# Earlier load and earlier folding of the rotary query weights in the first stage

A Trainium2 kernel in Tile, reviewed for correctness before it was run.

## The reference

~~~python
import math
import jax, jax.numpy as jnp
from jax import lax
import numpy as np
D_MODEL = 1024
BATCH = 1
SEQ = 1024
DEPTH = 1
DEC_BATCH = 1
DEC_SEQ = 1024
PAST_LEN = 128
D_MIX = D_MODEL
MLA_HEADS = 4
NOPE_DIM = 128
ROPE_DIM = 64
V_DIM = 128
QK_DIM = NOPE_DIM + ROPE_DIM
Q_LORA = 256
KV_LORA = 128
ROPE_THETA = 10000.0
Q_BLOCK = 128
MLA_WIDTH = MLA_HEADS * V_DIM
FOURIER_WIDTH = D_MIX - MLA_WIDTH
F_GROUPS = 8
F_GROUP_DIM = FOURIER_WIDTH // F_GROUPS
D_IN = Q_LORA + KV_LORA + ROPE_DIM + FOURIER_WIDTH
D_FF = int(math.ceil(8 * D_MODEL / 3 / 256) * 256)
N_MOD = 6
EPS = 1e-6
kernel_name = "hybrid_mla_fnet_adaln_encoder"
def rmsnorm(x, g):
    xf = x.astype(jnp.float32)
    y = xf * lax.rsqrt(jnp.mean(xf * xf, axis=-1, keepdims=True) + EPS)
    return (y * g.astype(jnp.float32)).astype(x.dtype)
def rope_tables(seq):
    pos = jnp.arange(seq, dtype=jnp.float32)
    inv = 1.0 / (ROPE_THETA ** (jnp.arange(0, ROPE_DIM, 2, dtype=jnp.float32) / ROPE_DIM))
    ang = pos[:, None] * inv[None, :]
    return jnp.cos(ang), jnp.sin(ang)
def apply_rope(x, cos, sin):
    half = ROPE_DIM // 2
    xf = x.astype(jnp.float32)
    x1, x2 = xf[..., :half], xf[..., half:]
    out = jnp.concatenate([x1 * cos - x2 * sin, x2 * cos + x1 * sin], axis=-1)
    return out.astype(x.dtype)
def mla_group(q_lat, kv_lat, k_pe, g_q_lat, w_uq, g_kv_lat, w_ukv):
    b, s, _ = q_lat.shape
    cos, sin = rope_tables(s)
    q = (rmsnorm(q_lat, g_q_lat) @ w_uq).reshape(b, s, MLA_HEADS, QK_DIM)
    q_nope, q_pe = q[..., :NOPE_DIM], q[..., NOPE_DIM:]
    q_pe = apply_rope(q_pe, cos[:, None, :], sin[:, None, :])
    kv = (rmsnorm(kv_lat, g_kv_lat) @ w_ukv).reshape(b, s, MLA_HEADS, NOPE_DIM + V_DIM)
    k_nope, v = kv[..., :NOPE_DIM], kv[..., NOPE_DIM:]
    k_pe = apply_rope(k_pe, cos, sin)
    scale = 1.0 / math.sqrt(QK_DIM)
    nb = s // Q_BLOCK
    qn = q_nope.reshape(b, nb, Q_BLOCK, MLA_HEADS, NOPE_DIM).transpose(1, 0, 2, 3, 4)
    qp = q_pe.reshape(b, nb, Q_BLOCK, MLA_HEADS, ROPE_DIM).transpose(1, 0, 2, 3, 4)
    def attend(args):
        qn_b, qp_b = args
        sc = (jnp.einsum('bqhd,bkhd->bhqk', qn_b, k_nope)
              + jnp.einsum('bqhr,bkr->bhqk', qp_b, k_pe)).astype(jnp.float32) * scale
        p = jax.nn.softmax(sc, axis=-1).astype(v.dtype)
        return jnp.einsum('bhqk,bkhd->bqhd', p, v)
    o = lax.map(attend, (qn, qp))
    return o.transpose(1, 0, 2, 3, 4).reshape(b, s, MLA_WIDTH)
def fourier_group(f_in, w_four):
    b, s, _ = f_in.shape
    f = f_in.reshape(b, s, F_GROUPS, F_GROUP_DIM).astype(jnp.float32)
    fr = jnp.real(jnp.fft.fft2(f, axes=(1, 3), norm='ortho')).astype(f_in.dtype)
    out = jnp.einsum('bsgc,gcd->bsgd', fr, w_four)
    return out.reshape(b, s, FOURIER_WIDTH)
def layer(x, c, w_ada, b_ada, g_mix, w_in, g_q_lat, w_uq, g_kv_lat, w_ukv, w_four,
          w_out, g_ffn, w_gate, w_up, w_down):
    mod = jax.nn.silu(c) @ w_ada + b_ada
    sh1, sc1, ga1, sh2, sc2, ga2 = [m[:, None, :] for m in jnp.split(mod, N_MOD, axis=-1)]
    h = rmsnorm(x, g_mix) * (1.0 + sc1) + sh1
    z = h @ w_in
    o1 = Q_LORA
    o2 = o1 + KV_LORA
    o3 = o2 + ROPE_DIM
    q_lat, kv_lat, k_pe, f_in = z[..., :o1], z[..., o1:o2], z[..., o2:o3], z[..., o3:]
    y_mla = mla_group(q_lat, kv_lat, k_pe, g_q_lat, w_uq, g_kv_lat, w_ukv)
    y_four = fourier_group(f_in, w_four)
    mix = jnp.concatenate([y_mla, y_four], axis=-1) @ w_out
    x = x + ga1 * mix
    h2 = rmsnorm(x, g_ffn) * (1.0 + sc2) + sh2
    ffn = (jax.nn.silu(h2 @ w_gate) * (h2 @ w_up)) @ w_down
    return x + ga2 * ffn
def setup_inputs(seed: int = 0) -> dict:
    key = jax.random.key(seed)
    ks = jax.random.split(key, 24)
    f32 = jnp.float32
    def nrm(k, shape, fan_in, mult=1.0):
        return jax.random.normal(k, shape, f32) * (mult * fan_in ** -0.5)
    def gain(k, shape):
        return 1.0 + 0.05 * jax.random.normal(k, shape, f32)
    return {
        "x_prompt": jax.random.normal(ks[0], (BATCH, SEQ, D_MODEL), f32),
        "x_sample": jax.random.normal(ks[1], (DEC_BATCH, DEC_SEQ, D_MODEL), f32),
        "c_prompt": jax.random.normal(ks[2], (BATCH, D_MODEL), f32),
        "c_sample": jax.random.normal(ks[3], (DEC_BATCH, D_MODEL), f32),
        "w_ada": nrm(ks[4], (DEPTH, D_MODEL, N_MOD * D_MODEL), D_MODEL, 0.5),
        "b_ada": 0.02 * jax.random.normal(ks[5], (DEPTH, N_MOD * D_MODEL), f32),
        "g_mix": gain(ks[6], (DEPTH, D_MODEL)),
        "w_in": nrm(ks[7], (DEPTH, D_MODEL, D_IN), D_MODEL),
        "g_q_lat": gain(ks[8], (DEPTH, Q_LORA)),
        "w_uq": nrm(ks[9], (DEPTH, Q_LORA, MLA_HEADS * QK_DIM), Q_LORA),
        "g_kv_lat": gain(ks[10], (DEPTH, KV_LORA)),
        "w_ukv": nrm(ks[11], (DEPTH, KV_LORA, MLA_HEADS * (NOPE_DIM + V_DIM)), KV_LORA),
        "w_four": nrm(ks[12], (DEPTH, F_GROUPS, F_GROUP_DIM, F_GROUP_DIM), F_GROUP_DIM),
        "w_out": nrm(ks[13], (DEPTH, D_MIX, D_MODEL), D_MIX),
        "g_ffn": gain(ks[14], (DEPTH, D_MODEL)),
        "w_gate": nrm(ks[15], (DEPTH, D_MODEL, D_FF), D_MODEL),
        "w_up": nrm(ks[16], (DEPTH, D_MODEL, D_FF), D_MODEL),
        "w_down": nrm(ks[17], (DEPTH, D_FF, D_MODEL), D_FF),
        "g_final": gain(ks[18], (D_MODEL,)),
    }
def reference(x_prompt, x_sample, c_prompt, c_sample, w_ada, b_ada, g_mix, w_in, g_q_lat,
              w_uq, g_kv_lat, w_ukv, w_four, w_out, g_ffn, w_gate, w_up, w_down, g_final):
    def trunk(x, c):
        for l in range(DEPTH):
            x = layer(x, c, w_ada[l], b_ada[l], g_mix[l], w_in[l], g_q_lat[l], w_uq[l],
                      g_kv_lat[l], w_ukv[l], w_four[l], w_out[l], g_ffn[l], w_gate[l],
                      w_up[l], w_down[l])
        return rmsnorm(x, g_final)
    y_prompt = trunk(x_prompt, c_prompt)
    y_sample = trunk(x_sample, c_sample)
    return (y_prompt, y_sample)
_drawn_inputs = setup_inputs
def setup_inputs(seed=0):
    import zlib
    import numpy as np
    out = dict(_drawn_inputs(seed))
    spreads = {}
    factors = {'b_ada': 2.799,
     'g_mix': 6.41,
     'g_q_lat': 8.0,
     'w_uq': 3.144,
     'g_kv_lat': 8.0,
     'g_ffn': 3.898}
    for name, (base, spread) in spreads.items():
        noise = np.random.default_rng([zlib.crc32(name.encode()), seed]).standard_normal(out[name].shape)
        drawn = base * np.exp(spread * noise) if base else spread * noise
        out[name] = __import__('jax').numpy.asarray(drawn.astype(out[name].dtype))
    for name, factor in factors.items():
        out[name] = (out[name] * factor).astype(out[name].dtype)
    return out
~~~

## The kernel before

This version passed the check below.

Parts that the change does not touch are left out, as marked.

~~~python
import functools
import math
from contextlib import ExitStack
import numpy as np
import concourse.bass as bass
import concourse.tile as tile
from concourse import mybir
from concourse.masks import make_identity
from concourse._compat import with_exitstack
F32 = mybir.dt.float32
F32R = mybir.dt.float32r
BF16 = mybir.dt.bfloat16
AF = mybir.ActivationFunctionType
ALU = mybir.AluOpType
AX = mybir.AxisListType
PSUM = bass.MemoryType.PSUM
DRAM = bass.MemoryType.DRAM
P = 128
D = 1024
N = 1024
NC = D // P
HEADS = 4
NOPE = 128
ROPE = 64
VD = 128
QL = 256
KVL = 128
DZ = QL + KVL + ROPE
G = 8
GD = 64
NOUT = 6
VALS = 18
FF = 2816
NF = FF // P
EPS = 1e-6
SCALE = 1.0 / math.sqrt(NOPE + ROPE)
NCOS = 256
NNYQ = 24
NZC = NCOS + NNYQ
NZS = 256
NCS = NZC + NZS
NY2 = 2 * NNYQ
ZOW = 4
NTE = 258
NT = 514
@with_exitstack
def hybrid_encoder_kernel(ctx: ExitStack, tc: tile.TileContext, a: dict):
# ... lines 48 to 54 left out
    def first(early, late):
        tc.add_manual_dep(late, early.name, mybir.DependencyInfo(mybir.DependencyClass.NoSync, mybir.DependencyReason.DATA),
                          reason="order")
    def behind():
        st = ExitStack()
        st.enter_context(tc.issue_after(here["a"]))
        st.enter_context(tc.issue_after(here["v"]))
        return st
    def mm3(out, lh, ll, rh, rl, first, last, cont=False):
        nc.tensor.matmul(out, lh, rh, start=first, stop=False, skip_group_check=cont)
        nc.tensor.matmul(out, lh, rl, start=False, stop=False, skip_group_check=cont)
        nc.tensor.matmul(out, ll, rh, start=False, stop=last, skip_group_check=cont)
    const = ctx.enter_context(tc.tile_pool(name="const", bufs=1))
    tiny = ctx.enter_context(tc.tile_pool(name="tiny", bufs=4))
    dram = ctx.enter_context(tc.tile_pool(name="dram", bufs=1, space=DRAM))
    ident = const.tile([P, P], F32, name="ident")
    make_identity(nc, ident)
    identr = const.tile([P, P], F32R, name="identr")
    nc.vector.tensor_copy(identr, ident)
    mhalf = const.tile([P, 2], F32, name="mhalf")
    nc.gpsimd.memset(mhalf, -0.5)
    cmask = const.tile([P, 8], F32, name="cmask")
    const.tile([P, 8], F32, name="phase")
    nc.sync.dma_start(cmask, a["cmask"])
    def rstd(ms, n, rest=None):
        v = tiny.tile([P, 2], F32, name="rs_v")[:, :n]
        y = tiny.tile([P, 2], F32, name="rs_y")[:, :n]
        w = tiny.tile([P, 2], F32, name="rs_w")[:, :n]
        r = tiny.tile([P, 2], F32, name="rs_r")[:, :n]
# ... lines 84 to 93 left out
    s1 = [const.tile([P, NC], F32, name=f"s1_{s}") for s in range(2)]
    sh1 = [const.tile([P, NC], F32, name=f"sh1_{s}") for s in range(2)]
    s2 = [const.tile([P, NC], F32, name=f"s2_{s}") for s in range(2)]
    sh2 = [const.tile([P, NC], F32, name=f"sh2_{s}") for s in range(2)]
    ga_d = dram.tile([P, 512], F32, name="ga_d")
    sc_d = dram.tile([P, NC, 32], F32, name="sc_d")
    wq_d = dram.tile([P, 2, 768], F32, name="wq_d")
    wo_d = dram.tile([P, 4, D], F32, name="wo_d")
    wm_d = [dram.tile([P, 4, D], F32, name=f"wm_d{s}") for s in range(2)]
    wn_d = dram.tile([NY2, D], F32, name="wn_d")
    hc_d = [dram.tile([P, 4, 4, 512], F32, name=f"hc_d{s}") for s in range(2)]
    lat_d = [[dram.tile([P, 4, N], F32, name=f"lat_d{s}{i}") for i in range(2)] for s in range(2)]
    ckv_d = [[dram.tile([P, 8, KVL], F32, name=f"ckv_d{s}{i}") for i in range(2)] for s in range(2)]
    fo_d = [dram.tile([N, D], F32, name=f"fo_d{s}") for s in range(2)]
    x2_d = [dram.tile([N, D], F32, name=f"x2_d{s}") for s in range(2)]
    s_d = [dram.tile([7, NF // 2, P, 512], F32, name=f"s_d{s}") for s in range(2)]
    t_d = dram.tile([4, NF // 2, P, 512], F32, name="t_d")
    h2_d = [dram.tile([P, NC, N], F32, name=f"h2_d{s}") for s in range(2)]
# ... lines 112 to 133 left out
    zp = zpool.enter_context(tc.tile_pool(name="zp", bufs=1, side="right", reuse_waits="tile"))
    zc = [zp.tile([P, 4, NZC], F32, name=f"zc{s}") for s in range(2)]
    zs = [zp.tile([P, 4, NZS], F32, name=f"zs{s}") for s in range(2)]
    zo = [zp.tile([ZOW, NZC], F32, name="zo"), zp.tile([1, NZC], F32, name="zo1")]
    with ExitStack() as st:
        p1b = st.enter_context(ExitStack())
        w2 = p1b.enter_context(tc.tile_pool(name="p1b", bufs=1, side="right", reuse_waits="tile"))
        w = st.enter_context(tc.tile_pool(name="p1", bufs=1, reuse_waits="tile"))
        pp = st.enter_context(tc.tile_pool(name="p1_ps", bufs=8, space=PSUM, reuse_waits="tile"))
        def bank():
            return pp.tile([P, 512], F32, tag="b", name="bank")
        def xtile():
            return w2.tile([P, D], F32, tag="x", name="xt", bufs=4)
        def stile(name):
            return w.tile([P, 512], F32, tag="sk", name=name, bufs=3)
        wuqT = w.tile([P, HEADS, QL], F32, tag="hh0", name="wuqT")
        wq = w.tile([P, 2, 768], F32, tag="hl1", name="wq")
        w.tile([P, 40], F32, name="phase_wz")
        wz_h = w.tile([P, NC, DZ], F32R, name="wz_h")
        wz_l = w.tile([P, NC, DZ], F32R, name="wz_l")
        wcs_h = w.tile([P, NC, NCS], F32R, name="wcs_h")
        wcs_l = w.tile([P, NC, NCS], F32R, name="wcs_l")
        ropec = w.tile([P, 8, ROPE], F32, name="ropec")
        ropes = w.tile([P, 8, ROPE], F32, name="ropes")
        c2 = w.tile([P, P], F32, name="c2")
        lw = w.tile([P, 4, P], F32, name="lw")
        zoc = [w.tile([P, NC, ZOW], F32R, name=f"zoc{i}") for i in range(2)]
        cT = w.tile([P, NC, 2], F32, name="cT")
        scT = w.tile([P, NC, 32], F32, name="scT")
        bT = w.tile([P, 48], F32, name="bT")
        gT = w.tile([P, 2, NC], F32, name="gT")
# ... lines 165 to 169 left out
        def wada_tile():
            return w2.tile([P, 4, 512], F32, tag="wada", name="wada", bufs=2)
# ... lines 172 to 188 left out
        def fold_loads():
            wukT = w.tile([P, HEADS, KVL], F32, tag="lh", name="wukT", bufs=2)
            nc.sync.dma_start(wukT, a["wukT"])
            nc.sync.dma_start(wuqT, a["wuqT"])
            gkvr = w.tile([P, KVL], F32, tag="t1", name="gkvr", bufs=2)
            nc.sync.dma_start(gkvr, a["gkvr"].partition_broadcast(P))
            gq = w.tile([P, 3], F32, name="gq")
            nc.sync.dma_start(gq, a["gq"])
            return wukT, gkvr, gq
        def fold_q(wukT, gkvr, gq):
            for h in range(HEADS):
                ps = bank().rearrange("p (a b) -> p a b", a=4)
                for c in range(2):
                    nc.tensor.matmul(ps[:, c, :], wuqT[:, h, c * P : (c + 1) * P], wukT[:, h, :], start=True, stop=True)
                    nc.vector.scalar_tensor_tensor(
                        out=wq[:, c, h * P : (h + 1) * P], in0=ps[:, c, :], scalar=gq[:, c : c + 1], in1=gkvr,
                        op0=ALU.mult, op1=ALU.mult)
        def wo_load(i, t):
            nc.sync.dma_start(t, a["w_out"][2 * i * P : 2 * (i + 1) * P, :].rearrange("(b p) n -> p b n", p=P))
            return t
        def fold_out(h, wo2, wuvT, gq):
            for g in range(2):
                gs = slice(512 * g, 512 * g + 512)
                ps = bank()
                nc.tensor.matmul(ps, wuvT[:, h, :], wo2[:, h % 2, gs], start=True, stop=True)
                so = stile("so")
                nc.vector.tensor_scalar(out=so, in0=ps, scalar1=gq[:, 2:3], scalar2=None, op0=ALU.mult)
                nc.sync.dma_start(wo_d[:, h, gs], so)
        def fold_pe(wpe, gq):
            for c in range(2):
                nc.vector.tensor_scalar(
                    out=wq[:, c, 512:768], in0=wpe[:, c, :], scalar1=gq[:, c : c + 1], scalar2=None, op0=ALU.mult)
            nc.sync.dma_start(wq_d, wq)
        def small_weights():
            w4 = w.tile([P, 4, 2, GD], F32, tag="gah0", name="w4")
# ... lines 224 to 230 left out
        def extras():
            cols1 = [(2 * D, D), (5 * D, D)]
            wo2 = wo_load(1, wada_tile().rearrange("p a b -> p (a b)").rearrange("p (a b) -> p a b", a=2))
            yield
            fold_out(2, wo2, wuvT, gq)
            wt = mod_load(0, cols1, wada_tile())
            yield
            fold_out(3, wo2, wuvT, gq)
            yield
            wo4 = []
            for c in range(NC):
# ... lines 242 to 249 left out
                yield
            with behind():
                small_weights()
            mr = mod_row(1)
# ... lines 254 to 257 left out
            for g in range(2):
                gs = slice(512 * g, 512 * g + 512)
                ga = [w.tile([P, 512], F32, tag=f"gah{s}", name="gah") for s in range(2)]
# ... lines 261 to 308 left out
        def norm(k):
            if ("x", k) not in st1:
                x_load(k)
            ms = tiny.tile([P, 2], F32, name="ms")
            xt = st1["x", k]
            for u in range(2):
                t = xt[u]
                jk = w.tile([P, D], BF16, tag="junk", name="junk", bufs=1)
# ... lines 317 to 320 left out
        def flip(k, g):
            s, j = pairs[k]
            if g == 0:
                st1["hf", k] = w2.tile([P, NC, 2, P], F32, tag="hf", name="hf", bufs=1)
                st1["hh", k] = w.tile([P, NC, 2, P], F32R, tag=f"hh{k % 2}", name="hh")
                st1["hl", k] = w.tile([P, NC, 2, P], F32R, tag=f"hl{k % 2}", name="hl")
# ... lines 327 to 341 left out
        def evenodd(k, i):
            hf = st1["hf", k] if i == 0 else st1.pop(("hf", k))
            f = w.tile([P, NC, P], F32, tag="eo", name="eo", bufs=1)
            fh = w.tile([P, NC, P], F32R, tag=f"eoh{i}", name="eoh", bufs=1)
            fl = w.tile([P, NC, P], F32R, tag=f"eol{i}", name="eol", bufs=1)
# ... lines 347 to 351 left out
        def zproj(k, u):
# ... lines 353 to 358 left out
            jk = w.tile([P, D], BF16, tag="junk", name="junk", bufs=1)
            mz = tiny.tile([P, 2], F32, name="mz")
            nc.scalar.activation(jk[:, :QL], pz[:, :QL], AF.Square, scale=1.0 / 16.0, accum_out=mz[:, 0:1])
            here["sq"] = nc.scalar.activation(jk[:, QL : QL + KVL], pz[:, QL : QL + KVL], AF.Square,
                                              scale=1.0 / math.sqrt(KVL), accum_out=mz[:, 1:2]).ins
            rz = rstd(mz, 2)
            sk = stile("lat")
            kp = pz[:, QL + KVL : DZ]
            t1 = w.tile([P, 2 * ROPE], F32, tag="t1", name="t1", bufs=2)
# ... lines 368 to 375 left out
            kv = w.tile([P, 2, KVL], F32R, tag="kv", name="kv", bufs=2)
# ... lines 377 to 380 left out
        def latents(k, u):
# ... lines 382 to 387 left out
            lh = w.tile([P, 512], F32R, tag="lh", name="lh", bufs=2)
            ll = w.tile([P, 512], F32R, tag="ll", name="ll", bufs=2)
            split(lh, ll, pl)
            for i, t in enumerate((lh, ll)):
                nc.sync.dma_start(lat_d[s][i][:, :, ti * P : ti * P + P], rd(t).rearrange("p (a b) -> p a b", a=4))
        def fourier_in(k, i):
# ... lines 394 to 423 left out
        def wide(tag, shape=(P, 4, 512)):
            return (w2 if tag == "hf" else w).tile(list(shape), F32, tag=tag, name="wide")
# ... lines 426 to 428 left out
        def wf_load(q):
            t = w.tile([P, 4, 256], F32, tag=("eoh0", "eol0", "eoh1", "eol1")[q], name="wf", bufs=1)
            nc.sync.dma_start(t, a["wfT"][:, :, 256 * q : 256 * q + 256])
            return t
        fq = fold_loads()
        gq = fq[2]
        nc.sync.dma_start(c2, a["c2"])
        ch = {0: chunk(0), 1: chunk(1), 2: chunk(2, "hh1"), 3: chunk(3, "hl0")}
# ... lines 437 to 453 left out
            prep_wcs(i, wf[i // 2])
        mod_mm(0, 4, ch[4])
        ch[7] = chunk(7)
        wz1 = wz_load(4, wide("hh1", (P, 4 * 512)))
        for i in range(4, 8):
            prep_wcs(i, wf[i // 2])
        mod_mm(0, 5, ch[5])
        nc.sync.dma_start(ropec, a["ropec"])
        nc.sync.dma_start(ropes, a["ropes"])
        x_load(1)
        wuvT = w.tile([P, HEADS, KVL], F32, tag="gah1", name="wuvT")
        nc.sync.dma_start(wuvT, a["wuvT"])
        wo2 = wo_load(0, wada_tile().rearrange("p a b -> p (a b)").rearrange("p (a b) -> p a b", a=2))
        wpe = w.tile([P, 2, HEADS * ROPE], F32, tag="lh", name="wpe", bufs=2)
        nc.sync.dma_start(wpe, a["wpe"])
        mod_mm(0, 6, ch[6])
        wz_split(0, wz0)
        mod_mm(0, 7, ch[7])
        mod_vecs(mod_row(0), bank, bT, gT, 0, 0, s1, sh1)
        for g in range(2):
            flip(0, g)
        with behind():
            wz_split(4, wz1)
        for g in range(2, 4):
            flip(0, g)
        evenodd(0, 0)
        zproj(0, 0)
        norm(1)
        evenodd(0, 1)
        nk = len(pairs)
        more = extras()
        def pair(k, also=None):
            if k + 2 < nk:
                x_load(k + 2)
            if also is not None:
                also(0)
            if k > 0:
                zproj(k, 0)
            if also is not None:
                with tc.issue_after(here["sq"]):
                    also(1)
            if 0 < k < nk - 1:
                flip(k + 1, 0)
                flip(k + 1, 1)
            next(more, None)
            zproj(k, 1)
            if k == 0:
                fold_out(0, wo2, wuvT, gq)
                flip(k + 1, 0)
                flip(k + 1, 1)
                fold_out(1, wo2, wuvT, gq)
                with tc.issue_after(here["sq"]):
                    fold_pe(wpe, gq)
            if k < nk - 1:
                latents(k, 0)
            if k + 1 < nk:
                flip(k + 1, 2)
                flip(k + 1, 3)
            if k + 2 < nk:
                norm(k + 2)
            next(more, None)
            fourier_in(k, 0)
            if k > 0:
# ... lines 517 to 532 left out
        wr = P2.enter_context(tc.tile_pool(name="praw", bufs=1, side="right", reuse_waits="tile"))
        tb = [[None] * 2, [None] * 2]
        zh = {}
        def zsplit(s):
            z = [[wr.tile([P, 4, NCOS], F32R, tag=f"z{k}{i}", name=f"zh{k}{i}", bufs=1) for i in range(2)]
                 for k in range(2)]
            od = [wr.tile([P, NCOS], F32R, tag=f"zo{i}", name=f"zod{i}", bufs=1) for i in range(2)]
# ... lines 540 to 549 left out
        def raw_tile(name):
            return wr.tile([P, NT], F32, tag="raw", name=name, bufs=5)
# ... lines 552 to 559 left out
        tb[0] = [wr.tile([P, 2, NT], F32R, name=f"tb0{i}") for i in range(2)]
        tm = wr.tile([P, NTE], F32R, name="tm")
        pair(nk - 1, zpart)
        with tc.issue_after(here["sq"]):
            for c in range(2):
                split(tb[0][0][:, c, :], tb[0][1][:, c, :], raws[0, c])
            nc.scalar.copy(tm, raws[2, 0][:, :NTE])
    S = {}
    def add_x(i):
# ... lines 569 to 571 left out
        pc = tiny.tile([P, 1], F32, name="pc")
        place = nc.gpsimd.tensor_tensor(out=pc, in0=S["rr"], in1=S["rr"], op=ALU.add).ins
        with tc.issue_after(place):
            nc.gpsimd.dma_start(fo_d[s][bs, gs], xs[s][bs, gs], accum_op=ALU.add)
    def half(name):
        return e.tile([P, 512], F32, tag="hv", name=name, bufs=2)
    def load_seq(s, lat):
        ckv = [e.tile([P, 8, KVL], F32R, tag=f"ckv{i}", name=f"ckv{i}", bufs=1) for i in range(2)]
# ... lines 580 to 584 left out
    def load_q(s, b):
        ql = [e.tile([P, 2, 256], F32R, tag=f"ql{i}", name=f"ql{i}", bufs=2) for i in range(2)]
# ... lines 587 to 589 left out
    def sk_tile():
        return e.tile([P, HEADS, P], F32R, tag="sk", name="qsk", bufs=2)
    def qp_tile():
        return e.tile([P, HEADS, P], F32R, tag="qp", name="qp", bufs=4)
    def qa_tiles():
        return [e.tile([P, 256], F32R, tag=f"qa{i}", name=f"qa{i}", bufs=3) for i in range(2)]
    def rope_q(s, b, u, bankf):
# ... lines 597 to 600 left out
        for c in range(2):
            mm3(pq[:, :256], ql[0][:, c, us], ql[1][:, c, us], wq_h[:, c, 512:], wq_l[:, c, 512:], c == 0, c == 1)
        pv = pq[:, :256].rearrange("p (h r) -> p h r", h=HEADS)
        t1 = half("qt1").rearrange("p (k h r) -> p k h r", k=2, h=HEADS)
        cb = rc[:, ti : ti + 1, :].broadcast_to([P, HEADS, ROPE])
        sb = rs[:, ti : ti + 1, :].broadcast_to([P, HEADS, ROPE])
        nc.vector.tensor_tensor(out=t1[:, 0], in0=pv, in1=cb, op=ALU.mult)
        nc.vector.tensor_tensor(out=t1[:, 1, :, :32], in0=pv[:, :, 32:], in1=sb[:, :, :32], op=ALU.mult)
# ... lines 609 to 614 left out
    def rope_flip(s, b, u, pt):
        sk = S.pop(("sk", s, b, u))
        for h in range(HEADS):
            nc.tensor.transpose(pt[:, h, :], sk[:, h, :], identr)
        qp = qp_tile()
# ... lines 620 to 630 left out
    def stage3_loads():
        wq_h = e.tile([P, 2, 768], F32R, name="wq_h")
        wq_l = e.tile([P, 2, 768], F32R, name="wq_l")
        half("hv")
        rc = e.tile([P, 8, ROPE], F32, name="rc")
        rs = e.tile([P, 8, ROPE], F32, name="rs")
        lat = [e.tile([P, 2, N], F32R, tag=f"lat0{i}", name=f"lat0{i}") for i in range(2)]
        sk_tile()
        load_q(0, 0)
        for c in range(2):
            wqr = e.tile([P, 768], F32, tag=f"ckv{c}", name="wqr", bufs=1)
# ... lines 642 to 649 left out
    with ExitStack() as st:
        early = st.enter_context(ExitStack())
        wa = early.enter_context(tc.tile_pool(name="p2a", bufs=1, reuse_waits="tile"))
        w = st.enter_context(tc.tile_pool(name="p2", bufs=1, side="right", reuse_waits="tile"))
        pp = st.enter_context(tc.tile_pool(name="p2_ps", bufs=8, space=PSUM, reuse_waits="tile"))
        def bank2():
            return pp.tile([P, 512], F32, tag="b", name="bank")
        wms = {}
        zn = [wa.tile([P, 4, NY2], F32R, name=f"zn{i}") for i in range(2)]
        zno = [wa.tile([P, NY2], F32R, name=f"zno{i}") for i in range(2)]
        An = [w.tile([P, 2, 2], F32R, name=f"An{i}") for i in range(2)]
        nyn = w.tile([P, 2], F32R, name="nyn")
        nyt = w.tile([P, 512], F32R, name="ny")
# ... lines 663 to 673 left out
        def dft(s):
            z, od = zh.pop(s)
            A = [w.tile([P, 2, 512], F32R, tag=f"A{i}", name=f"A{i}", bufs=1) for i in range(2)]
            B = [w.tile([P, 2, 512], F32R, tag=f"B{i}", name=f"B{i}", bufs=1) for i in range(2)]
# ... lines 678 to 701 left out
            def nyq_out():
                m = NY2
                ah = w.tile([P, 512], F32R, tag="ed0", name="nyh", bufs=3)
                al = w.tile([P, 512], F32, tag="ed1", name="nyl", bufs=3)
                bh = tiny.tile([P, 2], F32R, tag="pc", name="nybh")
                bl = tiny.tile([P, 2], F32, tag="pc", name="nybl")
# ... lines 708 to 734 left out
        def prep_wm(s, g):
            gs = slice(512 * g, 512 * g + 512)
            wm = [w.tile([P, 4, 512], F32R, tag=f"wm{g}{i}", name=f"wm{g}{i}", bufs=1) for i in range(2)]
# ... lines 738 to 746 left out
            wn = w.tile([P, 512], F32R, tag=f"wn{g}", name="wn", bufs=1)
            wnr = w.tile([P, 512], F32, tag="wnr", name="wnr", bufs=1)
            wnh = w.tile([P, 512], F32R, tag="wnh", name="wnh", bufs=1)
# ... lines 750 to 756 left out
        def fourier_out(s, ABn, j, g):
# ... lines 758 to 767 left out
            ea = w.tile([P, 512], F32, tag="ea", name="ea", bufs=3)
            nc.scalar.copy(ea, pa)
            ed = [w.tile([P, 512], F32, tag=f"ed{u}", name="ed", bufs=3) for u in range(2)]
# ... lines 771 to 780 left out
        tb[1] = [wa.tile([P, 2, 512], F32R, name=f"tb1{i}") for i in range(2)]
# ... lines 782 to 790 left out
        scT = wa.tile([P, NC, 32], F32, name="scT2")
        nc.sync.dma_start(scT, sc_d)
        bT = wa.tile([P, 48], F32, name="bT2")
        nc.sync.dma_start(bT, a["bT"])
        gT = wa.tile([P, 2, NC], F32, name="gT2")
# ... lines 796 to 806 left out
        def mod2_load(c):
            chunks[c] = wa.tile([P, 4, 512], F32, tag="wada2", name="wada2", bufs=4)
# ... lines 809 to 811 left out
        for s in range(2):
            for n in range(8):
# ... lines 814 to 818 left out
                if s == 1 and n == 7:
                    for u in range(2):
                        rope_flip(0, 0, u, pp.tile([P, 512], F32R, tag="b", name="pqt").rearrange("p (a b) -> p a b", a=4))
# ... lines 822 to 829 left out
                if s == 1 and n == 0:
# ... lines 831 to 833 left out
                    e = E3.enter_context(tc.tile_pool(name="p3e", bufs=1, side="left", reuse_waits="tile"))
                    wq_h, wq_l, rc, rs = stage3_loads()
                    with tc.issue_after(here["a"]):
                        nc.scalar.activation(tiny.tile([P, 1], F32, tag="pc", name="warm"), cmask[:, 0:1], AF.Exp)
            if s == 0:
                mr = wa.tile([P, 512], F32, name="modrow2")
# ... lines 840 to 845 left out
    tl = tail.enter_context(tc.tile_pool(name="p4", bufs=1, side="right", reuse_waits="tile"))
    tl_ps = tail.enter_context(tc.tile_pool(name="p4_ps", bufs=1, space=PSUM, side="right", reuse_waits="tile"))
    wv = [tl.tile([P, HEADS, D], F32R, tag=f"wv{i}", name=f"wv{i}") for i in range(2)]
    def gbank():
        return tl_ps.tile([P, 512], F32, tag="g", name="gb", bufs=2)
    def tbank(name, dt=F32):
        return tl_ps.tile([P, 4, P], dt, tag="t", name=name, bufs=2)
    def out_load(s, b, u):
        r0 = (2 * b + u) * P
        x2 = tl.tile([P, D], F32, tag="x2", name="x2", bufs=2)
        nc.sync.dma_start(x2, fo_d[s][r0 : r0 + P, :])
        S["x2", s, b, u] = x2
    def out_proj(s, b, u, g):
# ... lines 859 to 861 left out
        pm = gbank()
        for h in range(HEADS):
            mm3(pm, o[0][:, h, us], o[1][:, h, us], wv[0][:, h, gs], wv[1][:, h, gs], h == 0, h == HEADS - 1)
        here["v"] = nc.vector.tensor_tensor(out=x2[:, gs], in0=x2[:, gs], in1=pm, op=ALU.add).ins
    def norm2(s, b, u, pool, later=False):
# ... lines 867 to 869 left out
        ms = tiny.tile([P, 2], F32, name="ms2")
        xn = pool.tile([P, D], F32, tag="xn", name="xn", bufs=1)
        sq = nc.scalar.activation(xn, x2, AF.Square, scale=1.0 / 32.0, accum_out=ms[:, 0:1]).ins
        r = rstd(ms[:, 0:1], 1)
        S["xn", s, b, u] = xn
        def scale():
            here["n"] = sq, nc.vector.tensor_scalar(out=xn, in0=x2, scalar1=r[:, 0:1], scalar2=None, op0=ALU.mult).ins
        if later:
            S["scale"] = scale
        else:
            scale()
    def flip_h(s, b, u):
        r0 = (2 * b + u) * P
        xn = S.pop(("xn", s, b, u))
        for g in range(2):
            ht = tl.tile([P, 4, P], F32, tag="ht", name="ht", bufs=2)
# ... lines 886 to 903 left out
    with ExitStack() as st:
        w = st.enter_context(tc.tile_pool(name="p3", bufs=1, side="right", reuse_waits="tile"))
        pp = st.enter_context(tc.tile_pool(name="p3_ps", bufs=1, space=PSUM, reuse_waits="tile"))
        st.enter_context(E3)
        def scores(s, b, h, u):
# ... lines 909 to 911 left out
            ps = pp.tile([P, N], F32, tag="s", name="ps_s", bufs=2)
# ... lines 913 to 920 left out
            mx = tiny.tile([P, 1], F32, name="mx")
            nb = tiny.tile([P, 1], F32, name="nb")
            sm = tiny.tile([P, 1], F32, name="sm")
            rr = tiny.tile([P, 1], F32, name="rr")
            nc.vector.tensor_reduce(out=mx, in_=ps, axis=AX.X, op=ALU.max)
            here["nb"] = nc.vector.tensor_scalar(out=nb, in0=mx, scalar1=-SCALE, scalar2=None, op0=ALU.mult).ins
            p = w.tile([P, N], F32, tag="p", name="p", bufs=3)
# ... lines 928 to 932 left out
        def flip_p(s, b, h, u):
            p = S.pop(("p", s, b, h, u))
            if h % 2 == 0 and u == 0:
                S["pt", s, b, h // 2] = [[w.tile([P, 4, 4, P], F32R, tag=f"pt{k}{g}", name=f"pt{k}{g}", bufs=1) for k in range(2)]
# ... lines 937 to 944 left out
        def values(s, b, q):
            ckv = S[s][1]
            pts = S.pop(("pt", s, b, q))
            if q == 0:
                S["o", s, b] = [tl.tile([P, HEADS, 256], F32R, tag=f"o{i}", name=f"o{i}b{s}{b}", bufs=3) for i in range(2)]
# ... lines 950 to 954 left out
            split(o[0], o[1], po)
        items = [(s, b, h, u) for s in range(2) for b in range(4) for h in range(HEADS) for u in range(2)]
        nit = len(items)
        def gate_half(s, g):
            S["ga"] = e.tile([P, 512], F32, tag="gah", name="gah")
            nc.sync.dma_start(S["ga"], ga_d[32 * g + s, :].partition_broadcast(P))
        def comb_h(s, c):
            A = e.tile([P, 4, 512], F32, tag="lat00", name="hca")
            B = e.tile([P, 4, 512], F32, tag="lat01", name="hcb")
            for i in range(2):
                nc.sync.dma_start(A[:, 2 * i : 2 * i + 2, :], h2_d[s][:, c + 4 * i, :].rearrange("p (a b) -> p a b", a=2))
            a11, a21, a12, a22 = (A[:, i, :] for i in range(4))
            with tc.issue_after(here["p"]):
                add(B[:, 0, :], a21, a22, nc.gpsimd)
                sub(B[:, 1, :], B[:, 0, :], a11, nc.gpsimd)
# ... lines 970 to 972 left out
        def wv_load(s, g):
            gs = slice(512 * g, 512 * g + 512)
            raw4 = (w if s == 0 else e).tile([P, 4, 512], F32, tag=f"lat{1 - s}{g}", name="wvr4")
            for h in range(HEADS):
                raw = raw4[:, h, :]
                nc.sync.dma_start(raw, wo_d[:, h, gs])
                nc.gpsimd.tensor_tensor(out=raw, in0=raw, in1=S["ga"], op=ALU.mult)
                S["wv", h, g] = raw
        def wv_split(i):
            h, g = i % 4, i // 4
            gs = slice(512 * g, 512 * g + 512)
            with tc.issue_after(here["nb"]), tc.issue_after(here["exp"]):
                split(wv[0][:, h, gs], wv[1][:, h, gs], S.pop(("wv", h, g)))
        todo = {k: [] for k in range(nit)}
# ... lines 987 to 1000 left out
        for k in range(nit + 4):
# ... lines 1002 to 1008 left out
            if k < nit:
                s, b, h, u = items[k]
                scores(s, b, h, u)
                if "scale" in S:
                    with tc.issue_after(here["nb"]):
                        S.pop("scale")()
                if k == nit - 1:
                    with tc.issue_after(here["exp"]):
                        nc.scalar.activation(tiny.tile([P, 1], F32, tag="pc", name="warm"), cmask[:, 0:1], AF.Silu)
                nxt = items[k + 8 - k % 8] if k + 8 - k % 8 < nit else None
                i = k % 8
                if nxt is not None:
                    if i == 0:
                        load_q(*nxt[:2])
                    if i == 3 and nxt[1] == 0:
                        load_seq(nxt[0], [w.tile([P, 2, N], F32R, tag=f"lat1{i}", name=f"lat1{i}") for i in range(2)])
# ... lines 1025 to 1043 left out
    with ExitStack() as st:
        w = st.enter_context(tc.tile_pool(name="p5", bufs=1, reuse_waits="tile"))
        HK = (0, 5, 1, 6, 4, 3, 2)
        HSRC = {0: (0, 0), 1: (4, 0), 3: (4, 1), 4: 0, 5: 1, 6: 2, 2: 3}
        HSTAGE = (("H20", "H21", "H30", "H31", "H20", "H21", "X0"), ("H20", "H21", "H30", "H31", "H30", "H20", None))
        def quad(tag, dt=F32):
            return w.tile([P, 4, 512], dt, tag=tag, name=tag, bufs=1)
        def prep_h(H, s, n):
# ... lines 1052 to 1067 left out
            for i in range(ahead):
                load(i)
                if s == 0 and i == 0:
                    S["rgu"] = w.tile([P, 2, 1024], F32, tag="X0", name="rgu0", bufs=1)
# ... lines 1072 to 1089 left out
        def x3_load():
            X1 = quad("X1").rearrange("p a b -> p (a b)")
            for u in range(2):
                xn = X1[:, D * u : D * u + D]
                x2 = tl.tile([P, D], F32, tag="o0", name="x3", bufs=3) if u == 0 else xn
# ... lines 1095 to 1105 left out
        def norm3(u, jk=None):
            x2 = S.pop(("x2", 1, 3, u))
            nc.gpsimd.dma_start(x2_d[1][(6 + u) * P : (7 + u) * P, :], x2)
            ms = tiny.tile([P, 2], F32, name="ms2")
            if jk is None:
                jk = tl.tile([P, D], BF16, tag="ht", name="jk", bufs=2)
# ... lines 1112 to 1132 left out
        H = {}
        xb = tail.enter_context(tc.tile_pool(name="p4x", bufs=1, side="right", reuse_waits="tile"))
# ... lines 1135 to 1137 left out
        after_a, after_v = S.pop("tail")
        with tc.issue_after(after_a), tc.issue_after(after_v):
            next(prep)
            next(prep)
# ... lines 1142 to 1145 left out
            first(here["a"], S.pop(("tail", 7)))
        with tc.issue_after(S.pop(("tail", 4))):
            w0 = sums_w([r[:, 0, :512], r[:, 0, 512:], r[:, 1, :512], r[:, 1, 512:]], lambda i: wc[:, i, :], nc.vector)
            first(here["s"], S["tail", 3])
            with tc.issue_after(S.pop(("tail", 3))):
                next(prep)
                next(prep)
# ... lines 1153 to 1155 left out
        def prep_step(n):
            with tc.issue_after(here["v"]):
                for _ in range(n):
                    next(prep, None)
        for n in range(4):
# ... lines 1161 to 1163 left out
            if n == 2:
                fw = [tl.tile([P, 2, 512], F32R, tag=f"o{i}", name=f"fw{i}", bufs=3) for i in range(2)]
# ... lines 1166 to 1175 left out
        w5 = st.enter_context(tc.tile_pool(name="p5b", bufs=1, side="right", reuse_waits="tile"))
        pp = st.enter_context(tc.tile_pool(name="p5_ps", bufs=8, space=PSUM, reuse_waits="tile"))
        def bank():
            return pp.tile([P, 512], F32, tag="b", name="bank")
        def val():
            return w5.tile([P, 512], F32, tag="v", name="val", bufs=VALS)
        def hl(v):
            h = w5.tile([P, 512], F32R, tag="wh", name="wh", bufs=8)
            if "gf" not in S:
                S["gf"] = w5.tile([P, D], F32, name="gf")
                w5.tile([P, 2, 512], F32, tag="ga", name="tdb", bufs=1)
            l = w5.tile([P, 512], F32R, tag="wl", name="wl", bufs=8)
# ... lines 1188 to 1192 left out
        for s in range(2):
            def combos(n, first=False):
# ... lines 1195 to 1200 left out
                r = w.tile([P, 2, 1024], F32, tag=f"X{n % 2}", name="rgu", bufs=1)
# ... lines 1202 to 1215 left out
            def down_combos(f):
                wd_ = a["w_down"]
                b1 = w5.tile([P, 2, 512], F32, tag="ga", name="tdb", bufs=1)
# ... lines 1219 to 1263 left out
            A = {}
            late = None
            for n, f in enumerate(order):
# ... lines 1267 to 1276 left out
                def step(j, ps, k, first, src=src):
# ... lines 1278 to 1280 left out
                    if s == 0 and n == 1 and j + 2 < 7:
                        cur.append(hl(S["w1"][j + 2]))
                    with ExitStack() as after:
                        if j == 1:
                            after.enter_context(tc.issue_after(here["p1"]))
                        nxt.append(hl(src[j]))
                    if s == 0 and n == 1 and j == 4:
# ... lines 1288 to 1290 left out
                def then(j, src=src):
                    if not opening:
                        if pending and j in (1, 3):
                            with tc.issue_after(here["u"]):
                                pending.pop(0)()
                        return
                    if j == 0:
                        with tc.issue_after(here["p1"]):
                            got = {2: hl(w0[2])}
                            S["wl2"] = here["v"]
# ... lines 1301 to 1304 left out
                    elif j < 4:
                        if j == 1:
                            first(S.pop("wl2"), here["u"])
                        with tc.issue_after(here["u"]), behind():
                            for _ in range(2):
                                next(prep, None)
                            if j == 3:
                                S.pop("scale")()
                    elif j == 4:
                        with tc.issue_after(here["v"]):
                            S["w1"] = sums_w(src, lambda i: val(), nc.vector)
                    elif j == 6:
# ... lines 1317 to 1347 left out
                if n % 2 == 1:
                    late = (n // 2, A)
                    A = {}
                wts = nxt
            put_s(*late)
            ga = w5.tile([P, D], F32, tag="ga", name="ga2", bufs=1)
# ... lines 1354 to 1390 left out
            def prod2(ps, k, first, last, hook=None):
                for f in range(NF // 2):
                    if f % 2 == 0:
                        raw2 = w.tile([P, 2, 2, 512], F32, tag=f"X{f // 2 % 2}", name="draw", bufs=1)
# ... lines 1395 to 1412 left out
            def first_squares(half, t, v):
                m[half, t] = tiny.tile([P, 2], F32, name=f"ms_{half}")
                me[half, t] = tiny.tile([P, 1], F32, name=f"me_{half}")
# ... lines 1416 to 1443 left out
            def hooks(todo, also=None):
                def at(f):
                    if also is not None:
                        also(f)
                    if todo:
                        with behind():
                            todo.pop(0)()
                return at
            X = [bank() for _ in range(4)]
            Y = [bank() for _ in range(4)]
# ... lines 1454 to 1469 left out
            Z = [bank() for _ in range(4)]
# ... lines 1471 to 1508 left out
            X = Y = Z = None
            H = Hn
# ... lines 1511 to 1517 left out
def _constants():
    slots = _slots()
    f4 = np.float32
    inv = f4(1.0) / (f4(10000.0) ** (np.arange(0, ROPE, 2, dtype=f4) / f4(ROPE)))
    ang = (slots.astype(f4)[:, None] * inv[None, :].astype(f4)).astype(f4)
    c, s = np.cos(ang).astype(f4), np.sin(ang).astype(f4)
    ropec = np.concatenate([c, c], 1).reshape(8, P, ROPE).transpose(1, 0, 2)
    ropes = np.concatenate([-s, s], 1).reshape(8, P, ROPE).transpose(1, 0, 2)
    l = np.arange(32)
    cc = np.arange(GD)
# ... lines 1528 to 1562 left out
def _layout(i):
    slots = _slots()
    sq = {k: np.asarray(v)[0] for k, v in i.items() if k != "g_final"}
    c = np.stack([sq["c_prompt"], sq["c_sample"]])
    w_in, w_uq, w_ukv, w4 = sq["w_in"], sq["w_uq"], sq["w_ukv"], sq["w_four"]
    uq = w_uq.reshape(QL, HEADS, NOPE + ROPE)
    ukv = w_ukv.reshape(KVL, HEADS, NOPE + VD)
    rev = (GD - np.arange(GD)) % GD
    w4t = np.stack([w4, w4[:, rev, :]], 1).transpose(0, 3, 1, 2).reshape(4, P, 2, GD).transpose(1, 0, 2, 3)
    b = sq["b_ada"]
    bga = np.zeros((P, 512), b.dtype)
    for s in range(2):
        for j, o in enumerate((2 * D, 2 * D + 512, 5 * D, 5 * D + 512)):
            bga[32 * j + s] = b[o : o + 512]
    wgu = np.stack([sq["w_gate"], sq["w_up"]]).reshape(2, NC, P, NF, P).transpose(0, 3, 2, 1, 4)
    r = {
        "x0": sq["x_prompt"][slots], "x1": sq["x_sample"][slots],
        "cT": c.reshape(2, NC, P).transpose(2, 1, 0),
        "w_ada": sq["w_ada"], "bT": b.reshape(48, P).T, "bga": bga,
        "gT": np.stack([sq["g_mix"], sq["g_ffn"]]).reshape(2, NC, P).transpose(2, 0, 1),
        "wz": w_in[:, :DZ].reshape(NC, P, DZ).transpose(1, 0, 2),
        "wfT": w_in[:, DZ:].T.reshape(4, P, D).transpose(1, 0, 2),
        "wuqT": uq[:, :, :NOPE].transpose(2, 1, 0),
        "wpe": uq[:, :, NOPE:].reshape(2, P, HEADS * ROPE).transpose(1, 0, 2),
        "wukT": ukv[:, :, :NOPE].transpose(2, 1, 0),
        "wuvT": ukv[:, :, NOPE:].transpose(2, 1, 0),
        "gq": np.concatenate([sq["g_q_lat"].reshape(2, P).T, sq["g_kv_lat"].reshape(KVL, 1)], 1), "gkvr": sq["g_kv_lat"],
        "w4": w4t, "w_out": sq["w_out"], "wgu": wgu, "w_down": sq["w_down"], "g_final": np.asarray(i["g_final"]),
    }
    return {k: np.ascontiguousarray(v) for k, v in r.items()}
def kernel(**inputs):
# ... lines 1594 to 1598 left out
    for name, arr in {**_layout(inputs), **_constants()}.items():
        arrays[f"in_{name}_dram"] = arr
        aps[name] = nc.dram_tensor(f"in_{name}_dram", arr.shape, mybir.dt.from_np(arr.dtype), kind="ExternalInput").ap()
    for i in range(2):
        aps[f"y{i}"] = nc.dram_tensor(f"out_{i}_dram", (N, D), F32, kind="ExternalOutput").ap()
    with _tile.TileContext(nc) as tc:
        hybrid_encoder_kernel(tc, aps)
    r = _run(nc, [arrays], core_ids=[0])
# ... lines 1607 to 1609 left out
~~~

## The change

The rotary part of the query weight, `wpe`, is scaled by the latent gain and stored with the folded no-position part in `wq_d` for the attention stage. The change queues the `wpe` load ahead of the `wuvT` and `w_out` loads. It moves `fold_pe` from the middle of `pair(0)` to just after `evenodd(0, 0)`, ordered behind the latest vector work with `behind()`. This takes the fold out of the busy first pair and frees the `hl1` and `lh` slots sooner.

~~~diff
--- before.py
+++ after.py
@@ -460,13 +460,13 @@
         mod_mm(0, 5, ch[5])
         nc.sync.dma_start(ropec, a["ropec"])
         nc.sync.dma_start(ropes, a["ropes"])
         x_load(1)
+        wpe = w.tile([P, 2, HEADS * ROPE], F32, tag="lh", name="wpe", bufs=2)
+        nc.sync.dma_start(wpe, a["wpe"])
         wuvT = w.tile([P, HEADS, KVL], F32, tag="gah1", name="wuvT")
         nc.sync.dma_start(wuvT, a["wuvT"])
         wo2 = wo_load(0, wada_tile().rearrange("p a b -> p (a b)").rearrange("p (a b) -> p a b", a=2))
-        wpe = w.tile([P, 2, HEADS * ROPE], F32, tag="lh", name="wpe", bufs=2)
-        nc.sync.dma_start(wpe, a["wpe"])
         mod_mm(0, 6, ch[6])
         wz_split(0, wz0)
         mod_mm(0, 7, ch[7])
         mod_vecs(mod_row(0), bank, bT, gT, 0, 0, s1, sh1)
@@ -476,8 +476,10 @@
             wz_split(4, wz1)
         for g in range(2, 4):
             flip(0, g)
         evenodd(0, 0)
+        with behind():
+            fold_pe(wpe, gq)
         zproj(0, 0)
         norm(1)
         evenodd(0, 1)
         nk = len(pairs)
@@ -501,10 +503,8 @@
                 fold_out(0, wo2, wuvT, gq)
                 flip(k + 1, 0)
                 flip(k + 1, 1)
                 fold_out(1, wo2, wuvT, gq)
-                with tc.issue_after(here["sq"]):
-                    fold_pe(wpe, gq)
             if k < nk - 1:
                 latents(k, 0)
             if k + 1 < nk:
                 flip(k + 1, 2)
~~~

## The check

The check is the build for the chip, then a run in the instruction-level simulator with its race detector on. The run must end, and the outputs must be finite and agree with the reference within bounds. The ways it can end:

A. it passes
B. a data race: two accesses to the same memory (SBUF, PSUM or DRAM) that nothing orders, a PSUM bank conflict among them
C. a semaphore race: a wait that different increments can meet, or an increment or clear that is not ordered with a wait and can change what the wait sees
D. deadlock or hang: instructions wait on each other for ever, whether the build finds the cycle, the simulator stops, or the run times out
E. NaN or inf turns up in an output or on the way
F. wrong values: finite, but they differ from the reference by more than the check allows
G. a read of memory that was never written or still holds another tile's data, or an access out of bounds
H. the build refuses the kernel: no space, an operand or instruction that the hardware rules do not allow, or a check of the builder such as low-precision accumulation
I. the chip stops the program with an error

## The review, before the run

**wq and tag `hl1` (one slot).** This place deserves the least trust.
- `wq` and the odd pairs' low halves (`tag=f"hl{k % 2}"`) share one slot.
- `wq` is written by `fold_q` (columns 0 to 511) and `fold_pe` (512 to 767). `nc.sync.dma_start(wq_d, wq)` then reads it whole.
- `flip(1, 0)` is the first to ask for the slot again. The old trace placed `fold_pe` after `flip(1, 0)` and `flip(1, 1)`, so the slot's release hung on work traced later.
- Now all of `wq`'s accessors come before `flip(1, 0)`. The set of accessors is the same, and the release still includes the outgoing DMA. The slot wait becomes easier to meet.

**Is all of `wq` written before the store?** The call of `fold_q` is not shown.
- The steps crossed are `zproj(0, 0)`, `norm(1)`, `evenodd(0, 1)`, `x_load(2)`, the first `next(more)`, `zproj(0, 1)`, two `fold_out` calls and the first flips of pair 1.
- The first step of `extras` only loads `wo2`, and none of the others is a natural home for `fold_q`.
- `fold_q` also reads `wuqT` in `hh0`, which `flip(0, 0)` takes over, so its place is in the earlier hidden block. Columns 0 to 511 are therefore written before the store.

**wpe and tag `lh` (two slots).**
- The visible first-write order is `wukT`, `wpe`, `latents(0, 0)`, `latents(0, 1)`, before and after. The load moves only past `wuvT` (`gah1`) and `wo2` (`wada`), which use other tags.
- `wpe` takes the second slot. It is released earlier, since `fold_pe` is its only reader.
- Sizes match: 2 × 256 = 512 words, as for `wukT` (4 × 128) and `lh`. The tag already exists from `fold_loads`, so the pool does not grow.

**Ordering edges.**
- `behind()` needs `here["a"]` and `here["v"]`. The existing `with behind(): wz_split(4, wz1)` already uses both, so the keys exist.
- The edges point from the two `tensor_scalar` instructions to a vector instruction traced earlier, so they close no cycle. The block traces nothing on ScalarE, and the sync DMA gets no edge.
- `fold_pe` does not set `here`, so later users see the same anchors. Dropping `issue_after(here["sq"])` loses no data dependency, because `fold_pe` reads only `wpe`, `gq` and, in its store, `wq`.

**Head-of-line waits.**
- VectorE may now stall at `fold_pe` until `wpe` lands. The nearest loads visibly ahead of it are `chunk(7)`, `wz1`, the rope tables and `x_load(1)`.
- `chunk(7)` and `wz1` need slots freed by earlier `mod_mm` work. `x_load(1)` fills the third and fourth of four `x` slots.
- None of these needs vector work traced after `evenodd(0, 0)`. The load also no longer sits behind `wo2`, which needs a recycled `wada` slot. No deadlock follows.

**DMA ordering.** The Trainium skill page "DMA: Bandwidth & Descriptors" says that only the completion semaphore orders a dependent access, not the queue. The load into `wpe`, the store from `wq` and the later `wq_d` read in `stage3_loads` all go through pool tiles, so the framework emits those waits. The store only moves earlier.

**PSUM.** `fold_pe` touches no bank. The order in which `bank()` tiles are first written is unchanged.

**Operands.** `wpe`, `gq` and `wq` all start at partition 0. The skill page "VectorE: DVE Perf Modes" ties the two-input hang to inputs in different quadrants, which does not occur here. Dtypes are float32 throughout.

**Numerics and names.** The products are the same, with the same gain column per `c`. `wpe` and `gq` are bound before the new call. The old call is removed, so the fold is done once.

**Remaining risk.** The scheduler may pick a different instruction order and expose an older slot or race problem in hidden lines. The change only shortens lifetimes, so this is small.

Chances: A 93%, B 1%, C 0.5%, D 2.5%, E 0.5%, F 1%, G 1%, H 0.5%, I 0%.

Forecast: A

## The result

The version passed the check. It also gave the right result on a Trainium2 chip.

## An earlier try

An earlier version of this change deadlocked:

~~~text
DeadlockException: Deadlock detected!
Tile hl_584 (needed by I-593, InstTensorTensor from kernel.py::54) is waiting for a slot of tag 'hl1' of pool 'p1' (bufs=1); all of that tag's slots are held by wq_128.
Tile hf_825 (needed by I-833, InstActivation from kernel.py::339) is waiting for a slot of tag 'hf' (without tag= or offset=, a tile's tag is its name) of pool 'p1b' (bufs=1); all of that tag's slots are held by hf_582.
Tile xt_1050 (needed by I-1052, InstDMACopy from kernel.py::308) is waiting for a slot of tag 'x' of pool 'p1b' (bufs=4); all of that tag's slots are held by xt_513, xt_514, xt_768, xt_769.
If the tiles on a line above must be live at the same time, raise bufs= for their tag or give some of them another tag.
  line 1604, in kernel: with _tile.TileContext(nc) as tc:
~~~

From that version to this one:

~~~diff
--- before.py
+++ after.py
@@ -455,34 +455,36 @@
         mod_mm(0, 4, ch[4])
         ch[7] = chunk(7)
         wz1 = wz_load(4, wide("hh1", (P, 4 * 512)))
         for i in range(4, 8):
             prep_wcs(i, wf[i // 2])
         mod_mm(0, 5, ch[5])
         nc.sync.dma_start(ropec, a["ropec"])
         nc.sync.dma_start(ropes, a["ropes"])
         x_load(1)
+        wpe = w.tile([P, 2, HEADS * ROPE], F32, tag="lh", name="wpe", bufs=2)
+        nc.sync.dma_start(wpe, a["wpe"])
         wuvT = w.tile([P, HEADS, KVL], F32, tag="gah1", name="wuvT")
         nc.sync.dma_start(wuvT, a["wuvT"])
         wo2 = wo_load(0, wada_tile().rearrange("p a b -> p (a b)").rearrange("p (a b) -> p a b", a=2))
-        wpe = w.tile([P, 2, HEADS * ROPE], F32, tag="lh", name="wpe", bufs=2)
-        nc.sync.dma_start(wpe, a["wpe"])
         mod_mm(0, 6, ch[6])
         wz_split(0, wz0)
         mod_mm(0, 7, ch[7])
         mod_vecs(mod_row(0), bank, bT, gT, 0, 0, s1, sh1)
         for g in range(2):
             flip(0, g)
         with behind():
             wz_split(4, wz1)
         for g in range(2, 4):
             flip(0, g)
         evenodd(0, 0)
+        with behind():
+            fold_pe(wpe, gq)
         zproj(0, 0)
         norm(1)
         evenodd(0, 1)
         nk = len(pairs)
         more = extras()
         def pair(k, also=None):
             if k + 2 < nk:
                 x_load(k + 2)
             if also is not None:
@@ -496,20 +498,18 @@
                 flip(k + 1, 0)
                 flip(k + 1, 1)
             next(more, None)
             zproj(k, 1)
             if k == 0:
                 fold_out(0, wo2, wuvT, gq)
                 flip(k + 1, 0)
                 flip(k + 1, 1)
                 fold_out(1, wo2, wuvT, gq)
-                with behind():
-                    fold_pe(wpe, gq)
             if k < nk - 1:
                 latents(k, 0)
             if k + 1 < nk:
                 flip(k + 1, 2)
                 flip(k + 1, 3)
             if k + 2 < nk:
                 norm(k + 2)
             next(more, None)
             fourier_in(k, 0)
~~~

## Which parts matter

Each of these was run through the same check:

- the change without its part at lines 467 to 468 (from `wpe = w.tile([P, 2, HEADS * ROPE], F32, tag="lh", name="wpe", bufs=2)`) of the kernel before: passed the check
- the change without its part at lines 480 to 480 (from `zproj(0, 0)`) of the kernel before: produced NaN or inf ("NonfiniteError: wq_d_85 has 98304 nan elements, 100%")

## Why

**The `hl1` slot decides it.** In code order, `wq = w.tile([P, 2, 768], F32, tag="hl1", name="wq")` comes first. `flip` for an odd pair asks for the same single slot with `tag=f"hl{k % 2}"`, and the first such pair is k = 1. `wq` keeps the slot until its last accessor, which is `nc.sync.dma_start(wq_d, wq)` at the end of `fold_pe`.

In the passing version `fold_pe(wpe, gq)` stands after `evenodd(0, 0)`, before any `flip(1, ...)`. The calls just ahead of it and the SBUF tags they take are visible, though parts of their bodies are left out: `flip(0, ...)` takes `hf`, `hh0` and `hl0`, and `evenodd(0, 0)` takes `eo`, `eoh0` and `eol0`. None of these is `hl1`. So `behind()` can hold the fold behind that vector work, and nothing visible in that work depends on `wq` being released.

**The earlier try shows the slip.** As the diffs show it, that try is the kernel before with one line altered: `with tc.issue_after(here["sq"])` became `with behind()`, at the old place in `pair(0)`. There `flip(k + 1, 0)` comes before `fold_pe` in code order. The flip's low half, `hl_584`, waits for the slot held by `wq_128`. `wq` waits for `fold_pe`, which comes later in the code, and the new edge puts `fold_pe` behind vector work already traced. If that work is the write into `hl_584` or something that a dependency or an edge puts behind it, the circle is closed.

The assignment of `here["v"]` in the first stage is in left-out lines, so this last link is inferred. The single changed line and the tool's waiter and holder support it. The `hf` and `x` lines of the message are further waits that follow once `flip(1, 0)` cannot advance.

**Why the kernel before did not stop.** `here["sq"]` is a ScalarE activation. `issue_after` adds edges only for instructions on that instruction's engine. `fold_pe` traces VectorE instructions and a sync DMA, so the old wrapper gave it no edge. The scheduler was free to issue the fold ahead of the flip that waited for its slot.

**The call is the only path to `wq_d`.** Without the new call, and with the old one still deleted, the run reported "wq_d_85 has 98304 nan elements, 100%". That is 128 × 768, the size of one `wqr` read. The store sits inside `fold_pe`, so with no call nothing writes `wq_d`. Leaving the old call in beside the new one was not run.

**The place of the load does not decide it.** The run without the part at lines 467 to 468 passed. Taken in the same way as the other run, it keeps the old load beside the new one, and `fold_pe` reads the tile loaded after `wo2`. An early fold fed by that later load therefore also builds and gives right values. In the passing version `wpe` has the second of two `lh` slots, and its visible rivals `wukT` and `latents` keep their order.

**Numerics.** For each `c`, columns 512 to 767 of `wq` are still `wpe[:, c, :]` times `gq[:, c : c + 1]`, computed once. Only the time of issue moved.

**Not settled.** Whether the new place needs `behind()` at all was not run. No timing is shown, so any gain in speed is open.

## On a chip

This version also gave the right result on a Trainium2 chip. The Trainium skill's page "DMA: Bandwidth & Descriptors" says that only the full completion count shows the data has landed. Here the load of `wpe` and the store to `wq_d` go through pool tiles whose waits the framework emits, and nothing shown points to a difference between simulator and chip.

## The review in hindsight

The forecast was right. The deciding step was "Now all of `wq`'s accessors come before `flip(1, 0)`": it found the one-slot tag, placed waiter and holder in code order, and is, beside the place of the load, the point on which the earlier try and this version differ.

One argument is too weak as written: the edges point "to a vector instruction traced earlier, so they close no cycle". In the deadlocked try the edges also pointed to work traced earlier. A backward edge can close a circle when the earlier work waits for a slot that the later block frees. The stronger form also asks whether the anchor, or work that a dependency or an edge puts before it, waits for `hl1`; the visible tags of `flip(0, ...)` and `evenodd(0, 0)` give no sign of that.

The review also said that dropping `issue_after(here["sq"])` loses no data dependency. It did not notice that a ScalarE anchor gave the vector instructions of `fold_pe` no edge, which is why the old placement could work.

## What to carry to other kernels

When an ordering edge is added or a block is moved, list the slots that the block's last accesses release, and check whether the anchor, or anything that a dependency or an edge puts before it, waits for one of them. An edge to earlier-traced work is not safe by itself: the earlier try deadlocked with such an edge. Check the engine of the anchor too, since `issue_after` constrains only instructions on the same engine and a wrapper may be doing nothing. When a helper that also holds the only store is moved, confirm that exactly one call remains.
